# S5 input regrouping moved from a DRAM round trip on the sync queue to ScalarE copies across partition quadrants

A Trainium2 kernel in raw Bass, reviewed for correctness before it was run.

## The reference

~~~python
import math
import jax, jax.numpy as jnp
from jax import lax
import numpy as np
D_MODEL = 2048
BATCH = 1
SEQ = 256
DEPTH = 2
CHUNK = 64
N_MIXERS = 2
N_GDN_LAYERS = (DEPTH + 1) // 2
N_S5_LAYERS = DEPTH // 2
GDN_K_HEADS = 16
GDN_V_HEADS = 32
GDN_HEAD_K = 128
GDN_HEAD_V = 128
GDN_CONV = 4
GDN_KEY_DIM = GDN_K_HEADS * GDN_HEAD_K
GDN_VAL_DIM = GDN_V_HEADS * GDN_HEAD_V
GDN_CONV_DIM = 2 * GDN_KEY_DIM + GDN_VAL_DIM
GDN_PROJ_DIM = GDN_CONV_DIM + GDN_VAL_DIM + 2 * GDN_V_HEADS
S5_GROUP_CH = 16
S5_GROUPS = D_MODEL // S5_GROUP_CH
S5_STATE = 64
FF_DIM = 4 * D_MODEL
PLE_DIM = 256
NORM_EPS = 1e-6
L2_EPS = 1e-6
kernel_name = 'hybrid_gdn_s5_stream_encoder'
def rms_norm(x, g):
    xf = x.astype(jnp.float32)
    y = xf * lax.rsqrt(jnp.mean(xf * xf, axis=-1, keepdims=True) + NORM_EPS)
    return (y * g.astype(jnp.float32)).astype(x.dtype)
def l2_normalize(x):
    xf = x.astype(jnp.float32)
    return xf * lax.rsqrt(jnp.sum(xf * xf, axis=-1, keepdims=True) + L2_EPS)
def causal_depthwise_conv(x, w):
    k, c = w.shape
    return lax.conv_general_dilated(
        x, w[:, None, :].astype(x.dtype), window_strides=(1,), padding=[(k - 1, 0)],
        dimension_numbers=('NWC', 'WIO', 'NWC'), feature_group_count=c)
def gated_delta_rule_chunked(q, k, v, g, beta):
    bsz, seq, nh, dk = q.shape
    dv = v.shape[-1]
    nc = seq // CHUNK
    def to_chunks(t):
        return t.reshape(bsz, nc, CHUNK, nh, -1).transpose(0, 3, 1, 2, 4)
    q, k, v = to_chunks(q), to_chunks(k), to_chunks(v)
    g = to_chunks(g[..., None])[..., 0]
    beta = to_chunks(beta[..., None])[..., 0]
    gc = jnp.cumsum(g, axis=-1)
    idx = jnp.arange(CHUNK)
    causal = idx[:, None] >= idx[None, :]
    strict = idx[:, None] > idx[None, :]
    decay = jnp.where(causal, jnp.exp(jnp.minimum(gc[..., :, None] - gc[..., None, :], 0.0)), 0.0)
    kb = k * beta[..., None]
    m = jnp.where(strict, jnp.einsum('bhnid,bhnjd->bhnij', kb, k) * decay, 0.0)
    eye = jnp.eye(CHUNK, dtype=m.dtype)
    t_inv = lax.linalg.triangular_solve(eye + m, jnp.broadcast_to(eye, m.shape),
                                        left_side=True, lower=True, unit_diagonal=True)
    u = jnp.einsum('bhnij,bhnjd->bhnid', t_inv, v * beta[..., None])
    w = jnp.einsum('bhnij,bhnjd->bhnid', t_inv, kb * jnp.exp(gc)[..., None])
    qk = jnp.where(causal, jnp.einsum('bhnid,bhnjd->bhnij', q, k) * decay, 0.0)
    g_last = gc[..., -1]
    qg = q * jnp.exp(gc)[..., None]
    kd = k * jnp.exp(g_last[..., None] - gc)[..., None]
    def step(state, xs):
        qg_n, kd_n, w_n, u_n, qk_n, gl_n = xs
        v_new = u_n - jnp.einsum('bhck,bhkv->bhcv', w_n, state)
        o_n = (jnp.einsum('bhck,bhkv->bhcv', qg_n, state)
               + jnp.einsum('bhij,bhjv->bhiv', qk_n, v_new))
        state = state * jnp.exp(gl_n)[..., None, None] + jnp.einsum('bhck,bhcv->bhkv', kd_n, v_new)
        return state, o_n
    s0 = jnp.zeros((bsz, nh, dk, dv), jnp.float32)
    xs = tuple(jnp.moveaxis(t, 2, 0) for t in (qg, kd, w, u, qk, g_last))
    _, o = lax.scan(step, s0, xs)
    return o.transpose(1, 0, 3, 2, 4).reshape(bsz, seq, nh, dv)
def gdn_mixer(hn, w_in, conv_w, a_log, dt_bias, o_norm, w_out):
    bsz, seq, _ = hn.shape
    proj = hn @ w_in
    qkv = proj[..., :GDN_CONV_DIM]
    z = proj[..., GDN_CONV_DIM:GDN_CONV_DIM + GDN_VAL_DIM]
    b = proj[..., GDN_CONV_DIM + GDN_VAL_DIM:GDN_CONV_DIM + GDN_VAL_DIM + GDN_V_HEADS]
    a = proj[..., GDN_CONV_DIM + GDN_VAL_DIM + GDN_V_HEADS:]
    qkv = jax.nn.silu(causal_depthwise_conv(qkv, conv_w))
    q = qkv[..., :GDN_KEY_DIM].reshape(bsz, seq, GDN_K_HEADS, GDN_HEAD_K)
    k = qkv[..., GDN_KEY_DIM:2 * GDN_KEY_DIM].reshape(bsz, seq, GDN_K_HEADS, GDN_HEAD_K)
    v = qkv[..., 2 * GDN_KEY_DIM:].reshape(bsz, seq, GDN_V_HEADS, GDN_HEAD_V).astype(jnp.float32)
    rep = GDN_V_HEADS // GDN_K_HEADS
    q = jnp.repeat(l2_normalize(q), rep, axis=2) * (GDN_HEAD_K ** -0.5)
    k = jnp.repeat(l2_normalize(k), rep, axis=2)
    beta = jax.nn.sigmoid(b.astype(jnp.float32))
    g = -jnp.exp(a_log.astype(jnp.float32)) * jax.nn.softplus(a.astype(jnp.float32) + dt_bias.astype(jnp.float32))
    o = gated_delta_rule_chunked(q, k, v, g, beta)
    o = rms_norm(o, o_norm) * jax.nn.silu(z.reshape(bsz, seq, GDN_V_HEADS, GDN_HEAD_V).astype(jnp.float32))
    return o.reshape(bsz, seq, GDN_VAL_DIM).astype(hn.dtype) @ w_out
def s5_mixer(hn, w_in, lam_re, lam_im, log_step, b_re, b_im, c_re, c_im, d_skip, w_out):
    bsz, seq, _ = hn.shape
    u = (hn @ w_in).astype(jnp.float32)
    ug = u.reshape(bsz, seq, S5_GROUPS, S5_GROUP_CH).astype(jnp.complex64)
    lam = lax.complex(lam_re.astype(jnp.float32), lam_im.astype(jnp.float32))
    step = jnp.exp(log_step.astype(jnp.float32))[:, None]
    lam_bar = jnp.exp(lam * step)
    b_bar = lax.complex(b_re.astype(jnp.float32), b_im.astype(jnp.float32)) * ((lam_bar - 1.0) / lam)[..., None]
    bu = jnp.einsum('bsgc,gpc->bsgp', ug, b_bar)
    a = jnp.broadcast_to(lam_bar, bu.shape)
    def combine(left, right):
        a1, x1 = left
        a2, x2 = right
        return a1 * a2, a2 * x1 + x2
    _, states = lax.associative_scan(combine, (a, bu), axis=1)
    c = lax.complex(c_re.astype(jnp.float32), c_im.astype(jnp.float32))
    y = jnp.einsum('bsgp,gcp->bsgc', states, c).real.reshape(bsz, seq, D_MODEL)
    y = y + d_skip.astype(jnp.float32) * u
    h = jax.nn.gelu(y).astype(hn.dtype)
    vg = h @ w_out
    return vg[..., :D_MODEL] * jax.nn.sigmoid(vg[..., D_MODEL:])
def squared_relu_mlp(hn, w_up, w_down):
    return jnp.square(jax.nn.relu(hn @ w_up)) @ w_down
def setup_inputs(seed: int = 0) -> dict:
    key = jax.random.key(seed)
    ks = iter(jax.random.split(key, 40))
    def normal(shape, scale):
        return jax.random.normal(next(ks), shape, jnp.float32) * scale
    def gain(shape):
        return 1.0 + normal(shape, 0.02)
    x = normal((BATCH, SEQ, D_MODEL), 1.0)
    p = normal((DEPTH, BATCH, SEQ, PLE_DIM), 1.0)
    norm_mix = gain((DEPTH, D_MODEL))
    norm_mlp = gain((DEPTH, D_MODEL))
    norm_ple = gain((DEPTH, D_MODEL))
    norm_final = gain((D_MODEL,))
    gdn_w_in = normal((N_GDN_LAYERS, D_MODEL, GDN_PROJ_DIM), D_MODEL ** -0.5)
    gdn_conv_w = normal((N_GDN_LAYERS, GDN_CONV, GDN_CONV_DIM), GDN_CONV ** -0.5)
    gdn_a_log = jnp.log(jax.random.uniform(next(ks), (N_GDN_LAYERS, GDN_V_HEADS), jnp.float32, 1.0, 16.0))
    dt = jnp.exp(jax.random.uniform(next(ks), (N_GDN_LAYERS, GDN_V_HEADS), jnp.float32,
                                    math.log(1e-3), math.log(1e-1)))
    gdn_dt_bias = dt + jnp.log(-jnp.expm1(-dt))
    gdn_o_norm = gain((N_GDN_LAYERS, GDN_HEAD_V))
    gdn_w_out = normal((N_GDN_LAYERS, GDN_VAL_DIM, D_MODEL), GDN_VAL_DIM ** -0.5)
    s5_w_in = normal((N_S5_LAYERS, D_MODEL, D_MODEL), D_MODEL ** -0.5)
    n_idx = jnp.arange(S5_STATE, dtype=jnp.float32)
    s5_lam_re = -0.5 + normal((N_S5_LAYERS, S5_GROUPS, S5_STATE), 0.01)
    s5_lam_im = math.pi * n_idx + normal((N_S5_LAYERS, S5_GROUPS, S5_STATE), 0.01)
    s5_log_step = jax.random.uniform(next(ks), (N_S5_LAYERS, S5_GROUPS), jnp.float32,
                                     math.log(1e-3), math.log(1e-1))
    s5_b_re = normal((N_S5_LAYERS, S5_GROUPS, S5_STATE, S5_GROUP_CH), (2 * S5_GROUP_CH) ** -0.5)
    s5_b_im = normal((N_S5_LAYERS, S5_GROUPS, S5_STATE, S5_GROUP_CH), (2 * S5_GROUP_CH) ** -0.5)
    s5_c_re = normal((N_S5_LAYERS, S5_GROUPS, S5_GROUP_CH, S5_STATE), S5_STATE ** -0.5)
    s5_c_im = normal((N_S5_LAYERS, S5_GROUPS, S5_GROUP_CH, S5_STATE), S5_STATE ** -0.5)
    s5_d = normal((N_S5_LAYERS, D_MODEL), 1.0)
    s5_w_out = normal((N_S5_LAYERS, D_MODEL, 2 * D_MODEL), D_MODEL ** -0.5)
    mlp_w_up = normal((DEPTH, D_MODEL, FF_DIM), D_MODEL ** -0.5)
    mlp_w_down = normal((DEPTH, FF_DIM, D_MODEL), FF_DIM ** -0.5)
    ple_w_proj = normal((DEPTH, PLE_DIM, D_MODEL), PLE_DIM ** -0.5)
    ple_w_gate = normal((DEPTH, D_MODEL, D_MODEL), D_MODEL ** -0.5)
    return {'x': x, 'p': p, 'norm_mix': norm_mix, 'norm_mlp': norm_mlp, 'norm_ple': norm_ple,
            'norm_final': norm_final, 'gdn_w_in': gdn_w_in, 'gdn_conv_w': gdn_conv_w,
            'gdn_a_log': gdn_a_log, 'gdn_dt_bias': gdn_dt_bias, 'gdn_o_norm': gdn_o_norm,
            'gdn_w_out': gdn_w_out, 's5_w_in': s5_w_in, 's5_lam_re': s5_lam_re, 's5_lam_im': s5_lam_im,
            's5_log_step': s5_log_step, 's5_b_re': s5_b_re, 's5_b_im': s5_b_im, 's5_c_re': s5_c_re,
            's5_c_im': s5_c_im, 's5_d': s5_d, 's5_w_out': s5_w_out, 'mlp_w_up': mlp_w_up,
            'mlp_w_down': mlp_w_down, 'ple_w_proj': ple_w_proj, 'ple_w_gate': ple_w_gate}
def reference(x, p, norm_mix, norm_mlp, norm_ple, norm_final, gdn_w_in, gdn_conv_w, gdn_a_log,
              gdn_dt_bias, gdn_o_norm, gdn_w_out, s5_w_in, s5_lam_re, s5_lam_im, s5_log_step,
              s5_b_re, s5_b_im, s5_c_re, s5_c_im, s5_d, s5_w_out, mlp_w_up, mlp_w_down,
              ple_w_proj, ple_w_gate):
    h = x
    for i in range(DEPTH):
        j = i // N_MIXERS
        hn = rms_norm(h, norm_mix[i])
        if i % N_MIXERS == 0:
            mix = gdn_mixer(hn, gdn_w_in[j], gdn_conv_w[j], gdn_a_log[j], gdn_dt_bias[j],
                            gdn_o_norm[j], gdn_w_out[j])
        else:
            mix = s5_mixer(hn, s5_w_in[j], s5_lam_re[j], s5_lam_im[j], s5_log_step[j],
                           s5_b_re[j], s5_b_im[j], s5_c_re[j], s5_c_im[j], s5_d[j], s5_w_out[j])
        h = h + mix.astype(h.dtype)
        h = h + squared_relu_mlp(rms_norm(h, norm_mlp[i]), mlp_w_up[i], mlp_w_down[i]).astype(h.dtype)
        gate = jax.nn.sigmoid((rms_norm(h, norm_ple[i]) @ ple_w_gate[i]).astype(jnp.float32))
        h = h + (gate * (p[i] @ ple_w_proj[i]).astype(jnp.float32)).astype(h.dtype)
    return rms_norm(h, norm_final)
_drawn_inputs = setup_inputs
def setup_inputs(seed=0):
    import zlib
    import numpy as np
    out = dict(_drawn_inputs(seed))
    spreads = {}
    factors = {'norm_mix': 2.997,
     'norm_mlp': 2.721,
     'norm_ple': 64.0,
     'norm_final': 7.443,
     'gdn_o_norm': 4.522,
     's5_lam_re': 64.0,
     's5_lam_im': 25.416,
     's5_log_step': 29.608,
     's5_b_re': 35.664,
     's5_b_im': 35.736,
     's5_c_re': 35.952,
     's5_c_im': 34.84}
    for name, (base, spread) in spreads.items():
        noise = np.random.default_rng([zlib.crc32(name.encode()), seed]).standard_normal(out[name].shape)
        drawn = base * np.exp(spread * noise) if base else spread * noise
        out[name] = __import__('jax').numpy.asarray(drawn.astype(out[name].dtype))
    for name, factor in factors.items():
        out[name] = (out[name] * factor).astype(out[name].dtype)
    return out
~~~

## The kernel before

This version passed the check below.

Parts that the change does not touch are left out, as marked.

~~~python
import math
from contextlib import ExitStack
import concourse.bass as bass
from concourse import mybir
ALU = mybir.AluOpType
ACT = mybir.ActivationFunctionType
F32 = mybir.dt.float32
F32R = mybir.dt.float32r
def span(x, n):
    return slice(x, x + n) if isinstance(x, int) else bass.ds(x, n)
P = 128
NT = 256
D = 2048
KT = D // P
FF = 4 * D
KH = 16
QUARTERS = 4
QK = KT // QUARTERS
EPS = 1e-6
MAGIC = 12582912.0
C_ID, C_ONE, C_U, C_SAME, C_M16, C_L1, C_L2, C_HALF, C_T, C_PAR = 0, 128, 256, 384, 512, 640, 768, 896, 1152, 1408
C_EPS = 1414
V_MIX, V_MLP, V_PLE, V_FIN, V_D = 0, 32, 64, 96, 112
H_BETA, H_NGC, H_BHALF, H_BEXP, H_KD, H_COLS = 0, 4, 8, 12, 14, 16
GDN_CHUNKS = 6 * KH
OPENING = 3
LAM_PARAMS, N_PARAMS, SIDE_PARAMS = 4, 6, 10
UNITS = 32
TWO_PI_EXACT = 2 * math.pi
TWO_PI = 6.283185
PI_BELOW = 3.1415925
TP1, TP2 = 6.28125, 2029 / 2 ** 20
TP3 = 2 * math.pi - TP1 - TP2
class Sems:
    def __init__(self, nc, ctx):
        self._nc, self._ctx, self._made = nc, ctx, {}
    def __call__(self, name):
        if name not in self._made:
            self._made[name] = self._ctx.enter_context(self._nc.semaphore(name))
        return self._made[name]
def trunk(nc, t, out):
    with ExitStack() as ctx:
        S = Sems(nc, ctx)
        def sb(name, shape, dt=F32, scope=ctx):
            return scope.enter_context(nc.sbuf_tensor(name, shape, dt))
        bank = [ctx.enter_context(nc.psum_tensor(f"bank{i}", [P, 512], F32)) for i in range(8)]
# ... lines 47 to 108 left out
        T = [gs(f"T{i}", [P, 4, P]) for i in range(4)]
# ... lines 110 to 140 left out
        same_ch = sb("same_ch", [P, 64], F32, g5)
        sb("wp_stays", [P, 2, 2, P], F32, g5)
        b_pow = sb("b_pow", [P, 2, 2, 4, 32], F32, g5)
        c_pow = sb("c_pow", [P, 2, 2, 160], F32, g5)
        b_out = sb("b_out", [P, 512], F32, g5)
        r_out = sb("r_out", [P, 2, 2, 64], F32, g5)
        k_out = sb("k_out", [P, 224], F32, g5)
        powers = sb("powers", [P, 2, 4, 64], F32, g5)
        c_blk = sb("c_blk", [P, 2, 2, 64], F32, g5)
        d_blk = sb("d_blk", [P, 32], F32, g5)
        now = d_in[:, 8:32].rearrange("p (k a) -> p k a", a=2)
        g5.close()
        g6 = ExitStack()
        st = sb("st", [P, 4, 2, 64], F32, g6)
        x = sb("x", [P, 2, 2, 4, 64], F32, g6)
        x_sin = sb("x_sin", [P, 4, 2, 64], F32, g6)
        z5 = sb("z5", [P, 2, NT], F32, g6)
        uf = sb("uf", [P, 4, 4, 64], F32, g6)
        g6.close()
        gl = normed
        row_out = [raw[2 + g // 4][:, (g % 4) * 512:(g % 4 + 1) * 512] for g in range(8)]
        g2.close()
        h_dram = nc.dram_tensor("h_scratch", (P, KT, NT), F32, kind="Internal").ap()
        gc_dram = nc.dram_tensor("gc_scratch", (2, KH, 2 * P), F32, kind="Internal").ap()
        b_dram = nc.dram_tensor("b_scratch", (UNITS, P, 512), F32, kind="Internal").ap()
        c_dram = nc.dram_tensor("c_scratch", (UNITS, P, 4, P), F32, kind="Internal").ap()
        r_dram = nc.dram_tensor("r_scratch", (UNITS, P, 2, P), F32, kind="Internal").ap()
        k_dram = nc.dram_tensor("k_scratch", (UNITS * 64, 224), F32, kind="Internal").ap()
        u_dram = nc.dram_tensor("u_scratch", (KT, P, NT), F32, kind="Internal").ap()
        w_in_d = t["gdn_w_in"][0].rearrange("(kt p) n -> p kt n", p=P)
        split4 = "(c kt p) n -> c p kt n"
        w_gout_d = t["gdn_w_out"][0].rearrange(split4, p=P, c=2)
        w_up_d = [t["mlp_w_up"][l].rearrange("(kt p) n -> p kt n", p=P) for l in range(2)]
        w_down_d = [t["mlp_w_down"][l].rearrange(split4, p=P, c=4) for l in range(2)]
        w_gate_d = [t["ple_w_gate"][l].rearrange("(kt p) n -> p kt n", p=P) for l in range(2)]
        w_pp_d = [t["ple_w_proj"][l].rearrange("(kt p) n -> p kt n", p=P) for l in range(2)]
        w_s5i_d = t["s5_w_in"][0].rearrange("(kt p) n -> p kt n", p=P)
        w_s5o_d = t["s5_w_out"][0].rearrange("(kt p) n -> p kt n", p=P)
        plan, n0, t0 = {}, GDN_CHUNKS, GDN_CHUNKS
        shapes = [("gout", 8, 4, 2)]
        for l in range(2):
            if l == 1:
                shapes += [("s5in", 4, 4, 4), ("s5out", 8, 4, 4)]
            for hf in range(2):
                shapes += [(f"up{l}{hf}", 8, 4, 4), (f"down{l}{hf}", 8, 4, 2)]
            shapes += [(f"ple{l}", 4, 4, 4)]
        for name, rounds, chunks, tiles in shapes:
            plan[name] = (n0, t0, rounds, chunks, tiles)
            n0 += rounds * chunks
            t0 += rounds * tiles
        N_CHUNKS = n0
        def landed_before(n):
            if n < GDN_CHUNKS:
                return n // 3 + 1
            m = n - GDN_CHUNKS
            return m // 4 + 1 + (GDN_CHUNKS // 3 if m % 4 < 3 else 0)
        def raw_slot(n):
            return n % 3 if n < GDN_CHUNKS else (n - GDN_CHUNKS) % 4
        def gc_rows(r):
            at = gc_dram[:, r, :] if isinstance(r, int) else gc_dram[:, span(r, 1), :].rearrange("b o q -> b (o q)")
            return at.unsqueeze(0).to_broadcast([P, 2, 2 * P])
        def load(sp, slot, src, split_done):
            if split_done is not None:
                sp.wait_ge(S("lo_ready"), split_done)
            sp.dma_start(raw[slot][:, :].rearrange("p (k n) -> p k n", k=KT), src).then_inc(S(f"raw_landed{slot}"), 16)
        def split_hi(eng, n, q, slot, landed, reused=True, par=None, later=0):
            if q == 0:
# ... lines 208 to 271 left out
        def norm_scale(eng, k):
            eng.wait_ge(S("rms_root"), k + 1)
            eng.reciprocal(rms[:, :], rms[:, :]).then_inc(S("rms_ready"), 1)
            eng.wait_ge(S("rms_ready"), k + 1)
        def s5_rounds(eng, tile):
            for j in range(4):
                tile(0, j)
# ... lines 279 to 281 left out
            for j in range(4):
                tile(3, j)
        def ahead(i, j, d):
            return not isinstance(i, int) or 0 <= 4 * i + j + d < KT
        norm_of, h_done, upd = {}, {}, 0
# ... lines 287 to 294 left out
        K_FINAL, H_FINAL = k, upd
# ... lines 296 to 304 left out
        def idx(x, n=1):
            return slice(x, x + n) if isinstance(x, int) else bass.ds(x, n)
        def one_of(d, v):
            return d[v] if isinstance(v, int) else d[bass.ds(v, 1)][0]
        def s5_weights(eng, m):
            n0 = plan["s5in"][0]
            if m < KT:
                src = w_s5i_d[:, :, m * P:(m + 1) * P]
            else:
                j = m - KT
                src = w_s5o_d[:, :, (j % 2) * D + (j // 2) * P:(j % 2) * D + (j // 2 + 1) * P]
            load(eng, m % 4, src, 4 * (n0 + m) - 12)
        block = ctx.enter_context(nc.Block())
        @block.sync
        def _(sp):
# ... lines 320 to 334 left out
                        sp.wait_ge(S("dec_ready"), r + 1)
                        sp.dma_start(gcr[:, :, :].rearrange("p (b h) q -> p b (h q)", b=2),
                                     gc_rows(r + 1)).then_inc(S("gcr_in"), 16)
                    load(sp, (4 + c) % 3, w_in_d[:, :, span(r * step + base, P)], 24 * r + 4 * (c + 2))
            for c in range(2):
                n = GDN_CHUNKS - 2 + c
                col = 8192 + 256 * (KH - 1) + P * c
                load(sp, n % 3, w_in_d[:, :, col:col + P], 4 * (n - 2))
            def gout_src(i, j):
                return w_gout_d[j % 2][:, :, span(i * 256 + (j // 2) * P, P)] if not isinstance(i, int) else \
                    w_gout_d[j % 2][:, :, (2 * i + j // 2) * P:(2 * i + j // 2 + 1) * P]
            for j in range(4):
                n = GDN_CHUNKS + j
                if j == 3:
                    sp.wait_ge(S("mid_lo"), 1 + KH)
                    sp.wait_ge(S("h_saved"), 16)
                    sp.dma_start(h[:, :, :], h_dram).then_inc(S("h_loaded"), 16)
                load(sp, j, gout_src(0, j), 4 * (n - 2))
            def s5_parameters(v):
                if not isinstance(v, int) or v:
                    sp.wait_ge(S("spread"), v)
                for ri, nm in enumerate(("re", "im")):
                    sp.dma_start(b_in[:, ri, :, :], one_of(t[f"s5_b_{nm}"][0].rearrange(
                        "(c r g) p e -> c (g p) r e", g=2, r=2), v)).then_inc(S("bc_in"), 16)
                    sp.dma_start(c_in[0:64, ri, :], one_of(t[f"s5_c_{nm}"][0].rearrange(
                        "(c g) e p -> c (g e) p", g=4), v)).then_inc(S("bc_in"), 16)
                sp.dma_start(d_in[0:64, 0:1], one_of(t["s5_d"][0].rearrange("(c p o) -> c p o", p=64, o=1), v),
                             allow_slow_non_contiguous=True).then_inc(S("bc_in"), 16)
            def store_u(ct, j):
                sp.wait_ge(S("u_ready"), ct + 1)
                sp.dma_start(one_of(u_dram, ct), u[:, j % 2, :, :].rearrange("p t c -> p (t c)")).then_inc(S("u_saved"), 16)
            def load_uf(ct, j):
                if not isinstance(ct, int) or ct >= 4:
                    sp.wait_ge(S("y_done"), ct - 3)
                sp.wait_ge(S("u_saved"), ct * 16 + 16)
                src = one_of(u_dram, ct).rearrange("(a g) (t c) -> t g a c", g=32, t=4)
                for back in range(4):
                    sp.dma_start(uf[32 * back:32 * back + 32, j % 4, :, :], src[3 - back]).then_inc(S(f"u_in{j % 4}"), 16)
            def s5_tile(i, j):
                ct = i * 4 + j
                if ahead(i, j, 2):
                    store_u(ct + 2, j)
                    load_uf(ct + 2, j + 2)
            def sub_loads(name, i, j):
                n0 = plan[name][0]
                col = lambda step, off: span(i * step + off, P) if not isinstance(i, int) else slice(i * step + off, i * step + off + P)
                if name == "gout":
                    src = gout_src(i, j)
                elif name[:2] == "up":
                    src = w_up_d[int(name[2])][:, :, col(512, int(name[3]) * 4096 + j * P)]
                elif name[:4] == "down":
                    src = w_down_d[int(name[4])][2 * int(name[5]) + j % 2][:, :, col(256, (j // 2) * P)]
                elif name[:3] == "ple":
                    l = int(name[3])
                    src = w_gate_d[l][:, :, col(512, j * P)]
                elif name == "s5in":
                    src = w_s5i_d[:, :, col(512, j * P)]
                else:
                    src = w_s5o_d[:, :, col(256, (j % 2) * D + (j // 2) * P)]
                load(sp, j, src, i * 16 + (4 * (n0 + j) - (12 if name != "gout" else 8)))
                if name[:3] == "ple":
                    if l or not isinstance(i, int) or j >= 2:
                        sp.wait_ge(S("projected"), i * 4 + (16 * l + j - 1))
                    sp.dma_start(wp[:, j % 2, :, :], w_pp_d[l][:, :, col(512, j * P)]).then_inc(S(f"wp_in{j % 2}"), 16)
                if name in unit_of and j == 2:
                    s5_parameters(i + unit_of[name])
            for name, (n0, t0, rounds, chunks, tiles) in plan.items():
                first = 0
                if name == "ple0":
                    first = 1
                    for j in range(4):
                        sub_loads(name, 0, j)
                        if j == 1:
                            sp.wait_ge(S("C_ready"), UNITS)
                            sp.dma_start(pn[:, :, :], t["p"][0][0].rearrange("(b p) e -> p b e", p=P)).then_inc(S("p_in"), 16)
                if name == "s5in":
                    for j in range(4):
                        sub_loads(name, 0, j)
                    sp.wait_ge(S("b_saved"), 32 * UNITS)
                    sp.wait_ge(S("c_saved"), 16 * UNITS)
                    sp.wait_ge(S("k_saved"), 16 * UNITS)
                    for m in (4, 5):
                        s5_weights(sp, m)
                    for ct in range(2):
                        store_u(ct, ct)
                        load_uf(ct, ct)
                    s5_rounds(sp, s5_tile)
                    continue
                if name in ("gout", "s5out"):
                    first = 1
                with sp.Fori(first, rounds) as i:
                    for j in range(4):
                        sub_loads(name, i, j)
                if name == "s5out":
                    sp.wait_ge(S("s5_lo"), 1 + KT)
                    sp.dma_start(pn[:, :, :], t["p"][1][0].rearrange("(b p) e -> p b e", p=P)).then_inc(S("p_in"), 16)
            for i in range(8):
                sp.wait_ge(S("row_ready"), i + 1)
                sp.dma_start(out[0].rearrange("(b p) d -> b p d", p=P)[i % 2][:, (i // 2) * 512:(i // 2 + 1) * 512],
                             row_out[i]).then_inc(S(f"stored{i % 2}"), 16)
            for a in range(2):
                sp.wait_ge(S(f"stored{a}"), 64)
        @block.tensor
        def _(pe):
            for name in ("sq_summed", "sq_summed"):
                pe.sem_inc(S(name), 1)
            def turn_x(src, again):
                for g in range(8):
                    bk = (C, Dk, E, F)[g % 4]
                    if g >= 4:
                        pe.wait_ge(*((S("h0_ready"), g - 3) if again else (S("act_ready0"), 2 * (g - 4) + 2)))
                    for a in range(2):
                        for b in range(2):
                            mm = pe.transpose(bk[:, a * NT + b * P:a * NT + (b + 1) * P],
                                              src[:, b, (2 * g + a) * P:(2 * g + a + 1) * P], ident)
                    mm.then_inc(S("x_turned"), 1)
            pe.wait_ge(S("lam_in"), 16 * LAM_PARAMS)
# ... lines 452 to 631 left out
                    for b in range(2):
                        mm = pe.transpose(E[:, e * NT + b * P:e * NT + (b + 1) * P], pn[:, b, e * P:(e + 1) * P], ident)
                mm.then_inc(S("p_turned"), 1)
            def turn_c(v):
                pe.wait_ge(S("c_spread"), v + 1)
                if not isinstance(v, int) or v:
                    pe.wait_ge(S("c_copied"), v)
                for e in range(2):
                    mm = pe.transpose(A[:, e * P:(e + 1) * P], c_blk[:, e, :, :].rearrange("p g q -> p (g q)"), ident)
                mm.then_inc(S("c_turned"), 1)
            def turn_b_and_kernel(v):
                pe.wait_ge(S("B_ready"), v + 1)
                if not isinstance(v, int) or v:
                    pe.wait_ge(S("b_copied"), v)
                for a in range(2):
                    for ri in range(2):
                        mm = pe.transpose(C[:, (2 * a + ri) * P:(2 * a + ri + 1) * P],
                                          b_pow[:, a, ri, :, :].rearrange("p t q -> p (t q)"), ident)
                mm.then_inc(S("b_turned"), 1)
                pe.wait_ge(S("C_ready"), v + 1)
                if not isinstance(v, int) or v:
                    pe.wait_ge(S("k_copied"), v)
                for a in range(2):
                    for ri in range(2):
                        mm = pe.matmul(Dk[32 * a:32 * a + 32, 0:P], b_pow[:, a, ri, 0, :], c_pow[:, a, ri, 0:P],
                                       start=(ri == 0), stop=(ri == 1))
                mm.then_inc(S("k_done"), 1)
            def state_inputs(ct, i, j):
                pe.wait_ge(S(f"u_in{j}"), i * 64 + 64)
                pe.wait_ge(S(f"b_in{j % 2}"), i * 32 + 16 * (j // 2 + 1))
                if ahead(i, j, -2):
                    pe.wait_ge(S("rotated_in"), ct - 1)
                for a in range(4):
                    for ri in range(2):
                        mm = pe.matmul((A, B)[j % 2][:, (2 * a + ri) * 64:(2 * a + ri + 1) * 64], m_b[:, j % 2, a, ri, :],
                                       uf[:, j, a, :], start=True, stop=True)
                mm.then_inc(S("v_done"), 1)
            def outputs(ct, i, j):
                pe.wait_ge(S(f"c_in{j % 2}"), i * 160 + 80 * (j // 2 + 1))
                pe.wait_ge(S("x_ready"), ct + 1)
                if not isinstance(ct, int) or ct >= 2:
                    pe.wait_ge(S("z_ready"), ct - 1)
                for a in range(4):
                    dst = (C, Dk)[j % 2][:, a * 64:(a + 1) * 64]
                    later = (C, Dk)[j % 2][:, a * 64 + 1:(a + 1) * 64]
                    pe.matmul(dst, m_t[:, j % 2, a, :], uf[:, j, a, :], start=True, stop=False)
                    pe.matmul(later, m_c[:, j % 2, a, 0, :], x[:, j % 2, 0, a, 0:63], start=False, stop=False)
                    mm = pe.matmul(later, m_c[:, j % 2, a, 1, :], x[:, j % 2, 1, a, 0:63], start=False, stop=True)
                mm.then_inc(S("y_done"), 1)
            def by_channel(ct, j):
                pe.wait_ge(S("z_ready"), ct + 1)
                if not isinstance(ct, int) or ct >= 2:
                    pe.wait_ge(S("s5_lo"), ct)
                for t_ in range(4):
                    for a in range(4):
                        mm = pe.matmul((E, F)[j % 2][32 * a:32 * a + 32, t_ * 64:(t_ + 1) * 64], ident[:, 32 * t_:32 * t_ + 32],
                                       z5[:, j % 2, a * 64:(a + 1) * 64], start=True, stop=True)
# ... lines 689 to 695 left out
            def s5_in_tile(i, j):
# ... lines 697 to 699 left out
                for q in range(QUARTERS):
                    if ahead(i, j, 3):
                        multiply(pe, ct + (n0 + 3), q, (j + 1) % 2, (j + 1) % 2, act, tile_free=ct + (t0 + 2) if q == 0 else None)
                    elif q < 2:
                        s5_out_early(*((0, 0), (0, 1), (1, 0), (1, 1), (0, 2), (1, 2))[2 * (j - 1) + q])
                    if q == 0 and ahead(i, j, -1):
                        outputs(ct - 1, *back_one(i, j))
                    if q == 1 and ahead(i, j, -2):
                        by_channel(ct - 2, j)
            for name, (n0, t0, rounds, chunks, tiles) in plan.items():
# ... lines 710 to 713 left out
                if name == "s5in":
# ... lines 715 to 719 left out
                    for c in (1, 2):
                        for q in range(QUARTERS):
                            multiply(pe, n0 + c, q, c % 2, c % 2, act, tile_free=t0 + c - 1 if q == 0 else None)
                    s5_rounds(pe, s5_in_tile)
                    outputs(KT - 1, 3, 3)
                    for ct in (KT - 2, KT - 1):
# ... lines 726 to 780 left out
        def _(se):
# ... lines 782 to 784 left out
            def link(ins):
# ... lines 786 to 788 left out
                return ins
            def A_(dst, src, f=ACT.Copy, **kw):
                return se.activation(dst, src, f, **kw)
            params = [(rows[0:64, 3, :], t["s5_lam_re"][0].rearrange("(q g) p -> q (g p)", g=2), "lam_in"),
                      (rows[64:128, 3, :], t["s5_lam_im"][0].rearrange("(q g) p -> q (g p)", g=2), "lam_in"),
# ... lines 794 to 799 left out
                      (rows[112:128, 0, :], t["s5_d"][0].rearrange("(k p) -> k p", p=P), "params_in")]
            for dst, src, name in params:
                se.dma_start(dst, src, allow_slow_non_contiguous=dst.shape[-1] == 1).then_inc(S(name), 16)
            se.wait_ge(S("vectors_turned"), 1)
            link(A_(cf[:, 0:2, :].rearrange("p a b -> p (a b)"), F[:, 0:P]))
# ... lines 805 to 854 left out
            A_(ga[:, 11, :], ga[:, 11, :], ACT.Exp).then_inc(S("setup_functions"), 1)
            def gate_tanh(n, par, src, ready, v_ready, first=False):
                se.wait_ge(S(ready), v_ready)
                if not first:
                    se.wait_ge(S("gated"), n - 1)
                A_(tanh[:, par, :], src, ACT.Tanh, scale=0.5).then_inc(S("tanh_ready"), 1)
            fl = lambda a: a[:, :, :].rearrange("p m q -> p (m q)")
            def squares(r, gated):
# ... lines 863 to 1003 left out
            def head(r, last):
                for s in range(24):
                    ahead = {0: (0,), 1: (2,), 2: (3,), 3: (), 17: (17, 18, 19), 18: (), 19: ()}
                    def split(s_):
                        if s_ >= 8 and last:
# ... lines 1009 to 1013 left out
                        else:
                            split_hi(se, 6 * r + m, q, m % 3, 2 * r + m // 3 + 1, par=m % 2)
                    for s_ in ahead.get(s, (s,)):
                        split(s_)
                    if s in (10, 13):
# ... lines 1019 to 1062 left out
            def unit_out(v):
# ... lines 1064 to 1071 left out
                se.wait_ge(S("C_ready"), v + 1)
                se.dma_start(one_of(c_dram, v), c_pow[:, :, :, 32:160].rearrange("p a r q -> p (a r) q")).then_inc(S("c_saved"), 16)
                se.wait_ge(S("b_copied"), v + 1)
                se.dma_start(one_of(b_dram, v), b_out[:, :]).then_inc(S("b_saved"), 16)
            def kernel_out(v):
                se.wait_ge(S("K_ready"), v + 1)
# ... lines 1078 to 1085 left out
            def rotations(v):
                se.wait_ge(S("turns_ready"), v + 1)
                if not isinstance(v, int) or v:
                    se.wait_ge(S("b_saved"), v * 32)
                fl2 = lambda a: a.rearrange("p a n -> p (a n)")
                A_(fl2(r_out[:, 0, :, :]), fl2(chunk_turns[:, :, :]), ACT.Abs).then_inc(S("turn_sized"), 1)
                A_(fl2(r_out[:, 1, :, :]), fl2(chunk_turns[:, :, :]), ACT.Sin, scale=TWO_PI)
                se.wait_ge(S("turn_sized"), v + 1)
                A_(fl2(r_out[:, 0, :, :]), fl2(r_out[:, 0, :, :]), ACT.Sin, scale=-TWO_PI,
                   bias=tcol[:, 5:6]).then_inc(S("rot_made"), 1)
                se.wait_ge(S("rot_made"), v + 1)
                se.dma_start(one_of(r_dram, v), r_out[:, :, :, :].rearrange("p s a n -> p s (a n)")).then_inc(S("b_saved"), 16)
            def s5_unit(i, name, j):
                v = i + unit_of[name]
                if j == 0 and (not isinstance(v, int) or v):
                    unit_out(v - 1)
                if j == 1:
                    c_turned_out(v)
                if j == 2:
                    rotations(v)
                    if not isinstance(v, int) or v:
                        kernel_out(v - 1)
            def gelu(step, ct, j):
                if step == 0:
                    se.wait_ge(S("y_done"), ct + 1)
                    if not isinstance(ct, int) or ct:
                        se.wait_ge(S("z_ready"), ct)
                    A_(gl[:, 0, :], (C, Dk)[j % 2][:, 0:NT], ACT.Square, scale=math.sqrt(0.044715)).then_inc(S("gelu_sq"), 1)
                elif step == 1:
                    se.wait_ge(S("gelu_arg"), ct + 1)
                    A_(gl[:, 0, :], gl[:, 1, :], ACT.Tanh, scale=math.sqrt(2 / math.pi)).then_inc(S("gelu_tanh"), 1)
            def s5_hi(ct, i, j):
                se.wait_ge(S("z_turned"), ct + 1)
                A_(mid[:, idx(ct), 0:NT].rearrange("p o (c t) -> p (o c) t", t=4), (E, F)[j % 2][:, 0:NT].rearrange("p (t c) -> p c t", t=4),
                   scale=0.5).then_inc(S("s5_hi"), 1)
            def back(i, j, d):
                return (i, j - d) if j >= d else (i - 1, j - d + 4)
            def s5_tile(i, j):
                n0, t0 = plan["s5in"][0:2]
                ct = i * 4 + j
                if ahead(i, j, 2):
                    half_copy(se, ct + (n0 + 3), ct + (t0 + 2), j % 2)
                if ct + 6 < KT + 4:
                    s5_weights(se, ct + 6)
                for q in range(QUARTERS):
                    if ahead(i, j, 2):
                        split_hi(se, ct + (n0 + 4), q, j, i + landed_before(n0 + j + 4), par=j % 2)
                    if q == 2 and ahead(i, j, -1):
                        gelu(0, ct - 1, (j + 3) % 4)
                if ahead(i, j, -1):
                    gelu(1, ct - 1, (j + 3) % 4)
                if ahead(i, j, -2):
                    s5_hi(ct - 2, *back(i, j, 2))
            for name, (n0, t0, rounds, chunks, tiles) in plan.items():
                last_phase = name == list(plan)[-1]
                if name[:3] == "ple":
                    l = int(name[3])
                    if l:
                        se.wait_ge(S("p_turned"), 2)
                        A_(pT[:, :, :].rearrange("p e n -> p (e n)"), E[:, :]).then_inc(S("pT_ready"), 1)
                if name == "s5in":
                    with se.Fori(0, KT // 2) as i:
                        for a in range(2):
                            norm_hi(se, i * 2 + a, gain_of[name])
                    norm_root(se, norm_of[name])
                    for c in (1, 2, 3):
                        for q in range(QUARTERS):
                            split_hi(se, n0 + c, q, c, landed_before(n0 + c), par=c % 2)
                        if c < 3:
                            half_copy(se, n0 + c, t0 + c - 1, c - 1)
                    for ct in range(KT):
                        s5_tile(ct // 4, ct % 4)
                    for step in range(2):
                        gelu(step, KT - 1, 3)
                    for j in (2, 3):
                        s5_hi(12 + j, 3, j)
                    continue
                full = rounds - 1 if last_phase else rounds
                def product_round(i):
                    for j in range(4):
                        splits(i, name, j)
                        if name in norm_of and j == 0 and isinstance(i, int):
                            norm_root(se, norm_of[name])
                        if name == "ple0" and j == 0 and isinstance(i, int):
                            se.wait_ge(S("p_turned"), 1)
                            A_(pT[:, :, :].rearrange("p e n -> p (e n)"), E[:, :]).then_inc(S("pT_ready"), 1)
                            unit_out(UNITS - 1)
                        if name == "ple0" and j == 2 and isinstance(i, int):
                            kernel_out(UNITS - 1)
                        if name in unit_of:
                            s5_unit(i, name, j)
                        if tiles == 4 or j % 2:
                            tile_post(name, i, j, j if tiles == 4 else j // 2)
                if name == "up00":
                    se.wait_ge(S("t_in"), 16)
                product_round(0)
                with se.Fori(1, full) as i:
# ... lines 1183 to 1195 left out
        def _(gp):
# ... lines 1197 to 1209 left out
            assert len(side) == SIDE_PARAMS
            for dst, src in side:
                gp.dma_start(dst, src, allow_slow_non_contiguous=dst.shape[-1] == 1).then_inc(S("side_in"), 16)
            gp.wait_ge(S("gc_turned_out"), 1)
            gp.dma_start(gc_dram.rearrange("b i q -> (b i q)").rearrange("(k p) -> k p", p=P),
# ... lines 1215 to 1222 left out
            TT = gp.tensor_tensor
# ... lines 1224 to 1228 left out
            UNIT_STEPS = 16
# ... lines 1230 to 1258 left out
            BASE = done[0]
# ... lines 1260 to 1342 left out
            def load_r(ct, j):
                for h in range(2):
                    gp.dma_start(m_r[:, j % 2, :, 2 * h:2 * h + 2, :].rearrange("p s a n -> p s (a n)"),
                                 one_of(r_dram, ct * 2 + h)).then_inc(S(f"r_in{j % 2}"), 16)
            def load_c(ct, j):
                gp.dma_start(m_c[:, j % 2, :, :, :].rearrange("p (h a) r q -> p h (a r q)", h=2),
                             c_dram[idx(ct * 2, 2)].rearrange("h p x q -> p h (x q)")).then_inc(S(f"c_in{j % 2}"), 16)
                rows_ = k_dram[idx(ct * P, P)].rearrange("(a g) k -> g a k", g=32)
                for back in range(4):
                    gp.dma_start(m_t[32 * back:32 * back + 32, j % 2, :, :],
                                 rows_[:, :, 32 * back:32 * back + P]).then_inc(S(f"c_in{j % 2}"), 16)
            gp.wait_ge(S("b_saved"), 32 * UNITS)
            gp.wait_ge(S("c_saved"), 16 * UNITS)
# ... lines 1356 to 1361 left out
            gp.wait_ge(S("h_updated"), 1 + h_done["s5in"])
            def s5_tile(i, j):
                ct = i * 4 + j
                a = j % 2
                if ahead(i, j, -1):
                    gp.wait_ge(S("x_ready"), ct)
                gp.wait_ge(S("scanned"), ct + 1)
# ... lines 1369 to 1371 left out
                gp.wait_ge(S("x_turned_by_cos"), ct + 1)
                if ahead(i, j, -1):
                    gp.wait_ge(S("y_done"), ct)
                gp.tensor_tensor(x[:, a, 0, :, :], x_cos[:, :, 0, :], x_sin[:, :, 1, :], ALU.subtract)
                gp.tensor_tensor(x[:, a, 1, :, :], x_cos[:, :, 1, :], x_sin[:, :, 0, :], ALU.add).then_inc(S("x_ready"), 1)
                if ahead(i, j, 2):
                    load_b(ct + 2, i, j)
                    load_r(ct + 2, j)
                if ahead(i, j, 1):
                    load_c(ct + 1, j + 1)
            s5_rounds(gp, s5_tile)
        @block.vector
        def _(ve):
# ... lines 1385 to 1391 left out
            TT, TS, STT = ve.tensor_tensor, ve.tensor_scalar, ve.scalar_tensor_tensor
# ... lines 1393 to 1693 left out
                    ve.wait_ge(S("h_updated"), 1 + i * 2 + (h_done[name] + tj))
                    sum_halves(ve, tau, a, summed[:, a, :])
                    ve.wait_ge(S("acc_freed"), tau + 1)
                    hv = h[:, span(i * 2 + tj, 1), :]
                    TT(hv, hv, summed[:, a, :], ALU.add).then_inc(S("h_updated"), 1)
                if name in feeds and feeds[name][1] is not None and (name != "s5out" or j % 2):
                    norm_lo(ve, feeds[name][0], i * 2 + j // 2, feeds[name][1])
                    norm_add(ve, feeds[name][0], i * 2 + j // 2)
                if name[:3] == "ple" and not (isinstance(i, int) and i * 4 + j < 2):
                    norm_add(ve, feeds[name][0], i * 4 + (j - 1))
            def gelu(step, ct, j):
                if step == 0:
                    ve.wait_ge(S("gelu_sq"), ct + 1)
                    STT(gl[:, 1, :], gl[:, 0, :], 1.0, (C, Dk)[j % 2][:, 0:NT], ALU.add, ALU.mult).then_inc(S("gelu_arg"), 1)
                else:
                    ve.wait_ge(S("gelu_tanh"), ct + 1)
                    if not isinstance(ct, int) or ct >= 2:
                        ve.wait_ge(S("z_turned"), ct - 1)
                    STT(z5[:, j % 2, :], gl[:, 0, :], 1.0, (C, Dk)[j % 2][:, 0:NT], ALU.add, ALU.mult).then_inc(S("z_ready"), 1)
            def s5_lo(ct, j):
                ve.wait_ge(S("s5_hi"), ct + 1)
                tok = lambda a: a.rearrange("p o (c t) -> p (o c) t", t=4)
                STT(tok(mid[:, idx(ct), NT:2 * NT]), (E, F)[j % 2][:, 0:NT].rearrange("p (t c) -> p c t", t=4), 0.5, tok(mid[:, idx(ct), 0:NT]).bitcast(F32), ALU.mult,
                    ALU.subtract).then_inc(S("s5_lo"), 1)
            def input_ready(ct, tau, par):
                sum_halves(ve, tau, par, summed[:, par, :])
                ve.wait_ge(S("acc_freed"), tau + 1)
                if not isinstance(ct, int) or ct >= 2:
                    ve.wait_ge(S("u_saved"), ct * 16 - 16)
                by_turn = lambda a: a.rearrange("p (c t) -> p t c", t=4)
                TT(u[:, par, :, :], by_turn(summed[:, par, :]), by_turn(rms[:, :]), ALU.mult).then_inc(S("u_ready"), 1)
            def s5_tile(i, j):
                n0, t0 = plan["s5in"][0:2]
                ct = i * 4 + j
                a = j % 2
                split = lambda q: split_lo(ve, ct + (n0 + 4), q, j, j % 2) if ahead(i, j, 2) else None
                cos, sin = (m_r[:, a, k, :, :].unsqueeze(2).to_broadcast([P, 4, 2, 64]) for k in range(2))
                if ahead(i, j, 2):
                    input_ready(ct + 2, ct + (t0 + 2), j % 2)
                split(0)
                ve.wait_ge(S("v_done"), ct + 1)
                ve.wait_ge(S(f"r_in{a}"), i * 64 + 32 * (j // 2 + 1))
                V = (A, B)[a][:, :].rearrange("p (a r c) -> p a r c", a=4, r=2)
                TT(in_cos[:, :, :, :], V, cos, ALU.mult)
                TT(in_sin[:, :, :, :], V, sin, ALU.mult).then_inc(S("rotated_in"), 1)
                split(1)
                ve.wait_ge(S("rotated_in"), ct + 1)
                if ahead(i, j, -1):
                    ve.wait_ge(S("st_read"), ct)
                TT(st[:, :, 0, :], in_cos[:, :, 0, :], in_sin[:, :, 1, :], ALU.add)
                TT(st[:, :, 1, :], in_cos[:, :, 1, :], in_sin[:, :, 0, :], ALU.subtract).then_inc(S("st_ready"), 1)
                split(2)
                ve.wait_ge(S("st_ready"), ct + 1)
                for pr in range(4):
                    decay = s5v[:, 0, idx(ct * 4 + pr)].to_broadcast([P, 64])
                    for e in range(2):
                        last = ve.tensor_tensor_scan(st[:, pr, e, :], decay, st[:, pr, e, :], 0.0, ALU.mult, ALU.add)
                last.then_inc(S("scanned"), 1)
                split(3)
                ve.wait_ge(S("scanned"), ct + 1)
                if ahead(i, j, -1):
                    ve.wait_ge(S("x_ready"), ct)
                TT(x_cos[:, :, :, :], st[:, :, :, :], cos, ALU.mult).then_inc(S("x_turned_by_cos"), 1)
                if ahead(i, j, -1):
                    gelu(0, ct - 1, (j + 3) % 4)
                    gelu(1, ct - 1, (j + 3) % 4)
                if ahead(i, j, -2):
                    s5_lo(ct - 2, (j + 2) % 4)
            def splits(i, name, j):
# ... lines 1763 to 1767 left out
            for name, (n0, t0, rounds, chunks, tiles) in plan.items():
# ... lines 1769 to 1773 left out
                if name == "s5in":
# ... lines 1775 to 1779 left out
                    for c in (1, 2, 3):
                        for q in range(QUARTERS):
                            split_lo(ve, n0 + c, q, c, c % 2)
                        if c < 3:
                            input_ready(c - 1, t0 + c - 1, c - 1)
                    s5_rounds(ve, s5_tile)
                    for step in range(2):
                        gelu(step, KT - 1, 3)
# ... lines 1788 to 1812 left out
_INS = ["x", "p", "norm_mix", "norm_mlp", "norm_ple", "norm_final", "gdn_w_in", "gdn_conv_w", "gdn_a_log",
# ... lines 1814 to 1828 left out
def kernel(**inputs):
# ... lines 1830 to 1835 left out
    for name in _INS + ["constants"]:
        a = _constants() if name == "constants" else _np.ascontiguousarray(inputs[name])
        arrays[f"in_{name}_dram"] = a
        tensors[name] = nc.dram_tensor(f"in_{name}_dram", a.shape, _mybir.dt.from_np(a.dtype), kind="ExternalInput").ap()
    out = nc.dram_tensor("out_0_dram", (1, NT, D), _mybir.dt.float32, kind="ExternalOutput").ap()
# ... lines 1841 to 1844 left out
~~~

## The change

The S5 phase needs each projected input tile `u` rearranged so that four time steps of 32 channels sit stacked on the partitions of `uf`. The earlier version stored `u` to a DRAM scratch and read it back with four strided DMAs per tile. This version lets ScalarE copy the sixteen 32-partition blocks directly from `u` to `uf` in SBUF. The copies are interleaved with the weight splitting, and one semaphore, `u_in`, is raised four times per tile. It drops the scratch tensor, two DMA latencies per tile and the sync engine's S5 loop.

~~~diff
--- before.py
+++ after.py
@@ -165,9 +165,8 @@
         b_dram = nc.dram_tensor("b_scratch", (UNITS, P, 512), F32, kind="Internal").ap()
         c_dram = nc.dram_tensor("c_scratch", (UNITS, P, 4, P), F32, kind="Internal").ap()
         r_dram = nc.dram_tensor("r_scratch", (UNITS, P, 2, P), F32, kind="Internal").ap()
         k_dram = nc.dram_tensor("k_scratch", (UNITS * 64, 224), F32, kind="Internal").ap()
-        u_dram = nc.dram_tensor("u_scratch", (KT, P, NT), F32, kind="Internal").ap()
         w_in_d = t["gdn_w_in"][0].rearrange("(kt p) n -> p kt n", p=P)
         split4 = "(c kt p) n -> c p kt n"
         w_gout_d = t["gdn_w_out"][0].rearrange(split4, p=P, c=2)
         w_up_d = [t["mlp_w_up"][l].rearrange("(kt p) n -> p kt n", p=P) for l in range(2)]
@@ -359,23 +358,8 @@
                     sp.dma_start(c_in[0:64, ri, :], one_of(t[f"s5_c_{nm}"][0].rearrange(
                         "(c g) e p -> c (g e) p", g=4), v)).then_inc(S("bc_in"), 16)
                 sp.dma_start(d_in[0:64, 0:1], one_of(t["s5_d"][0].rearrange("(c p o) -> c p o", p=64, o=1), v),
                              allow_slow_non_contiguous=True).then_inc(S("bc_in"), 16)
-            def store_u(ct, j):
-                sp.wait_ge(S("u_ready"), ct + 1)
-                sp.dma_start(one_of(u_dram, ct), u[:, j % 2, :, :].rearrange("p t c -> p (t c)")).then_inc(S("u_saved"), 16)
-            def load_uf(ct, j):
-                if not isinstance(ct, int) or ct >= 4:
-                    sp.wait_ge(S("y_done"), ct - 3)
-                sp.wait_ge(S("u_saved"), ct * 16 + 16)
-                src = one_of(u_dram, ct).rearrange("(a g) (t c) -> t g a c", g=32, t=4)
-                for back in range(4):
-                    sp.dma_start(uf[32 * back:32 * back + 32, j % 4, :, :], src[3 - back]).then_inc(S(f"u_in{j % 4}"), 16)
-            def s5_tile(i, j):
-                ct = i * 4 + j
-                if ahead(i, j, 2):
-                    store_u(ct + 2, j)
-                    load_uf(ct + 2, j + 2)
             def sub_loads(name, i, j):
                 n0 = plan[name][0]
                 col = lambda step, off: span(i * step + off, P) if not isinstance(i, int) else slice(i * step + off, i * step + off + P)
                 if name == "gout":
@@ -414,12 +398,8 @@
                     sp.wait_ge(S("c_saved"), 16 * UNITS)
                     sp.wait_ge(S("k_saved"), 16 * UNITS)
                     for m in (4, 5):
                         s5_weights(sp, m)
-                    for ct in range(2):
-                        store_u(ct, ct)
-                        load_uf(ct, ct)
-                    s5_rounds(sp, s5_tile)
                     continue
                 if name in ("gout", "s5out"):
                     first = 1
                 with sp.Fori(first, rounds) as i:
@@ -656,9 +636,9 @@
                         mm = pe.matmul(Dk[32 * a:32 * a + 32, 0:P], b_pow[:, a, ri, 0, :], c_pow[:, a, ri, 0:P],
                                        start=(ri == 0), stop=(ri == 1))
                 mm.then_inc(S("k_done"), 1)
             def state_inputs(ct, i, j):
-                pe.wait_ge(S(f"u_in{j}"), i * 64 + 64)
+                pe.wait_ge(S("u_in"), ct * 4 + 4)
                 pe.wait_ge(S(f"b_in{j % 2}"), i * 32 + 16 * (j // 2 + 1))
                 if ahead(i, j, -2):
                     pe.wait_ge(S("rotated_in"), ct - 1)
                 for a in range(4):
@@ -1113,8 +1093,16 @@
                     A_(gl[:, 0, :], (C, Dk)[j % 2][:, 0:NT], ACT.Square, scale=math.sqrt(0.044715)).then_inc(S("gelu_sq"), 1)
                 elif step == 1:
                     se.wait_ge(S("gelu_arg"), ct + 1)
                     A_(gl[:, 0, :], gl[:, 1, :], ACT.Tanh, scale=math.sqrt(2 / math.pi)).then_inc(S("gelu_tanh"), 1)
+            def regroup(ct, back):
+                if back == 0:
+                    se.wait_ge(S("u_ready"), ct + 1)
+                    if ct >= 4:
+                        se.wait_ge(S("y_done"), ct - 3)
+                for a in range(4):
+                    mm = A_(uf[32 * back:32 * back + 32, ct % 4, a, :], u[32 * a:32 * a + 32, ct % 2, 3 - back, :])
+                mm.then_inc(S("u_in"), 1)
             def s5_hi(ct, i, j):
                 se.wait_ge(S("z_turned"), ct + 1)
                 A_(mid[:, idx(ct), 0:NT].rearrange("p o (c t) -> p (o c) t", t=4), (E, F)[j % 2][:, 0:NT].rearrange("p (t c) -> p c t", t=4),
                    scale=0.5).then_inc(S("s5_hi"), 1)
@@ -1129,8 +1117,9 @@
                     s5_weights(se, ct + 6)
                 for q in range(QUARTERS):
                     if ahead(i, j, 2):
                         split_hi(se, ct + (n0 + 4), q, j, i + landed_before(n0 + j + 4), par=j % 2)
+                        regroup(ct + 2, q)
                     if q == 2 and ahead(i, j, -1):
                         gelu(0, ct - 1, (j + 3) % 4)
                 if ahead(i, j, -1):
                     gelu(1, ct - 1, (j + 3) % 4)
@@ -1150,8 +1139,11 @@
                     norm_root(se, norm_of[name])
                     for c in (1, 2, 3):
                         for q in range(QUARTERS):
                             split_hi(se, n0 + c, q, c, landed_before(n0 + c), par=c % 2)
+                        if c > 1:
+                            for place in range(4):
+                                regroup(c - 2, place)
                         if c < 3:
                             half_copy(se, n0 + c, t0 + c - 1, c - 1)
                     for ct in range(KT):
                         s5_tile(ct // 4, ct % 4)
@@ -1718,9 +1710,9 @@
             def input_ready(ct, tau, par):
                 sum_halves(ve, tau, par, summed[:, par, :])
                 ve.wait_ge(S("acc_freed"), tau + 1)
                 if not isinstance(ct, int) or ct >= 2:
-                    ve.wait_ge(S("u_saved"), ct * 16 - 16)
+                    ve.wait_ge(S("u_in"), ct * 4 - 4)
                 by_turn = lambda a: a.rearrange("p (c t) -> p t c", t=4)
                 TT(u[:, par, :, :], by_turn(summed[:, par, :]), by_turn(rms[:, :]), ALU.mult).then_inc(S("u_ready"), 1)
             def s5_tile(i, j):
                 n0, t0 = plan["s5in"][0:2]
~~~

## The check

The check is the build for the chip, then a run in the instruction-level simulator with its race detector on. The run must end, and the outputs must be finite and agree with the reference within bounds. The ways it can end:

A. it passes
B. a data race: two accesses to the same memory (SBUF, PSUM or DRAM) that nothing orders, a PSUM bank conflict among them
C. a semaphore race: a wait that different increments can meet, or an increment or clear that is not ordered with a wait and can change what the wait sees
D. deadlock or hang: instructions wait on each other for ever, whether the build finds the cycle, the simulator stops, or the run times out
E. NaN or inf turns up in an output or on the way
F. wrong values: finite, but they differ from the reference by more than the check allows
G. a read of memory that was never written or still holds another tile's data, or an access out of bounds
H. the build refuses the kernel: no space, an operand or instruction that the hardware rules do not allow, or a check of the builder such as low-precision accumulation
I. the chip stops the program with an error

## The review, before the run

**Index mapping: safe.** The old path gave `uf[32*back+g, slot, a, c] = u[32*a+g, t=3-back, c]`. The new `A_(uf[32 * back:32 * back + 32, ct % 4, a, :], u[32 * a:32 * a + 32, ct % 2, 3 - back, :])` gives the same. Both sides are [32, 64] fp32 with unit step and start on a quadrant. `ct` is a Python int on ScalarE, so `ct % 4` and `ct >= 4` are static.

**Semaphore counts: safe.** Each tile adds 4 to `u_in`, always from ScalarE and in order.
- PE waits for `ct * 4 + 4`, which is the end of `regroup(ct)`.
- VectorE waits for `ct * 4 - 4` before rewriting `u[:, par]`, which is the end of `regroup(ct-2)`, the last reader of that half.
- Tiles 0 and 1 are regrouped in the prologue. Tiles 2 to 15 come from `ahead(i, j, 2)` with ct 0 to 13. The total is 64.

**Reuse of `uf` slots: safe.** `regroup(ct, 0)` waits for `y_done >= ct-3`, so `outputs(ct-4)`, the last reader of the slot, is done.

**Deadlock: none found.**
- `regroup(0)` needs `u_ready` 1. That needs `half_copy` of tile t0, which ScalarE issued at c=1.
- `regroup(1)` needs `half_copy` of t0+1, which is issued at c=2.
- In `s5_tile(T)`, `regroup(T+2, 0)` needs VectorE's `input_ready(T+2)`. That needs the `half_copy` at the top of the same ScalarE tile and `u_in >= 4(T+1)`, which was reached in tile T-2.
- Its `y_done >= T-1` is weaker than the existing wait in `gelu(0, T-1)`.

**Sync queue running ahead: safe.** Without `s5_rounds`, it reaches the `s5out` loads early. `load` still waits for `lo_ready` at 4(n-3), and the `pn` load still waits for `s5_lo`.

**Least trusted: the memory under `uf`.** `g5` is closed and `g6` is opened at once, so the `g6` tensors lie over the `g5` ones.
- In floats per partition from `same_ch`, `k_out` is 2496–2720, `r_out` 2240–2496 and `b_out` 1728–2240.
- In `g6`, `st` 512, `x` 1024, `x_sin` 512 and `z5` 512 put `uf` at 2560–3584.
- Slot 0 is 2560–2816, over columns 64–223 of `k_out`.
- If hidden `g5` tensors precede `same_ch`, slots 0 and 1 slide onto `r_out`, `b_out` or `c_pow`. These are also sources of outgoing DMAs.

The old writer of `uf` was the sync queue. It issued `load_uf` only after `sp.wait_ge(S("b_saved"), 32 * UNITS)`, `c_saved` and `k_saved`. Those waits remain on the sync queue, but the writer is now ScalarE.

placeholder No visible ScalarE line afterwards waits for their completion. Issuing a DMA does not order its read before a later ScalarE write. The Trainium skill page "DMA: Bandwidth & Descriptors" says only the full completion count gives that order.

Indirect order was looked for:
- Weights m=4 and 5 are loaded after the sync engine's waits. `split_hi` of chunk 4 therefore covers `regroup(2)` and later.
- `regroup(0)` and `regroup(1)` follow only chunks 2 and 3, whose loads come before those waits.
- Their `u_ready` comes from VectorE's sum of PE products, which does not visibly depend on the GpSimd loads that wait for the saves.
- PE's `b_in` wait comes later, in `state_inputs`.

The last `k_out` read and the first `uf` writes therefore appear unordered, although they are far apart in time. A hidden wait in the omitted VectorE or PE prologue would close this.

`z5`, `st` and `x` stay ordered, through the GpSimd waits and `v_done`/`y_done`.

**Numerics:** an fp32 Copy does not change the values.

Chances: A 30, B 58, C 2, D 3, E 1, F 2, G 1, H 3, I 0.

Forecast: B

## The result

The version failed with a data race.

~~~text
RaceCondition: Single-core race (core 0)
WRITE(uf) without proper synchronization with prior op READ(c_pow) that updates c_saved to 512, but this WRITE only waited on c_saved >= 496. The prior op is SDMA packets on HWDGE queue of Activation (qActDynamicHW) engines 0,1,2,3,4,5,6,7,8,9,10,11,12,13,14,15 (#134 on engine 0).
Prior Instruction I-9487 : ACT DMACopy wait:S[C_ready]>=32 out=[dt.float32@c_scratch_set+2031616:[[128, 512], [1, 1], [1, 128]]] in=[dt.float32@c_pow_set+32:[[640, 128], [160, 4], [1, 128]]] queue=qActDynamicHW mode=Copy oob_is_err=True cce_op=AluOpType.bypass single_packet=False ant_dge_precooked=False  update:S[c_saved]+=16
Current Instruction I-9823 : ACT Activation wait:S[u_ready]>=1 out=[dt.float32@uf_set:[[1024, 32], [1, 64]]] in=[dt.float32@u_set+192:[[512, 32], [1, 64]], 0, 1, 0] func=ActivationFunctionType.Copy 
~~~

## The repair

A later version passed the same check. Against the failing version:

~~~diff
--- before.py
+++ after.py
@@ -1090,18 +1090,22 @@
                     se.wait_ge(S("y_done"), ct + 1)
                     if not isinstance(ct, int) or ct:
                         se.wait_ge(S("z_ready"), ct)
                     A_(gl[:, 0, :], (C, Dk)[j % 2][:, 0:NT], ACT.Square, scale=math.sqrt(0.044715)).then_inc(S("gelu_sq"), 1)
                 elif step == 1:
                     se.wait_ge(S("gelu_arg"), ct + 1)
                     A_(gl[:, 0, :], gl[:, 1, :], ACT.Tanh, scale=math.sqrt(2 / math.pi)).then_inc(S("gelu_tanh"), 1)
             def regroup(ct, back):
                 if back == 0:
+                    if ct == 0:
+                        se.wait_ge(S("b_saved"), 32 * UNITS)
+                        se.wait_ge(S("c_saved"), 16 * UNITS)
+                        se.wait_ge(S("k_saved"), 16 * UNITS)
                     se.wait_ge(S("u_ready"), ct + 1)
                     if ct >= 4:
                         se.wait_ge(S("y_done"), ct - 3)
                 for a in range(4):
                     mm = A_(uf[32 * back:32 * back + 32, ct % 4, a, :], u[32 * a:32 * a + 32, ct % 2, 3 - back, :])
                 mm.then_inc(S("u_in"), 1)
             def s5_hi(ct, i, j):
                 se.wait_ge(S("z_turned"), ct + 1)
                 A_(mid[:, idx(ct), 0:NT].rearrange("p o (c t) -> p (o c) t", t=4), (E, F)[j % 2][:, 0:NT].rearrange("p (t c) -> p c t", t=4),
~~~

## Why

**The two accesses.** The prior operation writes `c_scratch_set+2031616`. One unit of `c_scratch` holds 128 × 4 × 128 = 65536 floats, and 31 × 65536 = 2031616. It is therefore the store of the last unit, v = 31, which ScalarE issues by `unit_out(UNITS - 1)` in `ple0`. It raises `c_saved` to 32 × 16 = 512.

The current instruction reads `u_set+192` and writes `uf_set` at offset 0, 64 columns on 32 partitions. Offset 192 is `3 - back` = 3 with `back` = 0, in half 0 of `u`. It waits on `u_ready` >= 1. That is `regroup(0, 0)` with `a` = 0, the first write of `uf` in the program.

**Why they touch the same bytes.** `g5.close()` is followed by `g6 = ExitStack()`, so `uf` is laid over the `g5` tensors, and the message says `c_pow` is one it meets. Counted from `same_ch`, `c_pow` covers floats 1088–1728; counted from the start of `g6`, `uf` starts at 2560. If tensors are simply stacked, left-out `g5` tensors must come first and take more than 832 floats. Lines 110 to 140 would show this.

**Why nothing orders them.** ScalarE issues both, the DMA first. Issuing a DMA starts it but does not finish it. Its source is known to be free when the full count arrives, and ScalarE had established only 496, which is 31 stores. That value probably comes from a wait before `c_pow` is overwritten for unit 31. The wait itself is not printed.

Before the change the writer of `uf` was the sync queue. It issued `load_uf` after `sp.wait_ge(S("c_saved"), 16 * UNITS)` and its two companions. The change moved the writer to ScalarE and left those waits on the sync queue. In the printed code they first reach ScalarE through chunk 4's weights, which the sync queue loads after them. Chunk 4's `split_hi` precedes `regroup(2, 0)`, so in the printed code tiles 0 and 1 are regrouped without the order.

**The repair.** Under `if ct == 0`, ahead of the first copy, ScalarE now waits for all three totals. `se.wait_ge(S("c_saved"), 16 * UNITS)` is 512, the count in the message, and it removes the reported pair. ScalarE runs in order, so one wait before the first `uf` write covers all later ones. This is a cure: the old bytes are known to have been read before they are overwritten.

It adds no cycle in the printed code. The `c_saved` and `b_saved` stores stand earlier in ScalarE's own stream, and the sync queue already waited for the same three totals.

**The other two waits.** The message does not call for `b_saved` or `k_saved`. They cover `b_out`, `r_out` and `k_out`, which follow `c_pow` in the same scope. If tensors are simply stacked and more than 832 floats come first, `b_out` may lie under slots 0 and 1, while `r_out` starts above 3072 and `k_out` above 3328, so they can meet only slot 2 or later, where chunk 4 already carries the order. `rotations` shows ScalarE waiting for `b_saved` only up to v × 32, which is 992 of 1024 for the last unit. Whether a repair with the `c_saved` line alone would pass is not run. The run stopped at its first race and the full layout is not printed.

The index mapping, the `u_in` counts and the sync engine's removed loop are unchanged by the repair.

## On a chip

Nothing on the chip would order the two either: the Trainium skill page "DMA: Bandwidth & Descriptors" says that only the full completion count shows a DMA's data has landed. If the last store were still reading, values of `u` could go into `c_scratch` for unit 31 and give wrong outputs without an error. In the code the store is issued in `ple0`, long before the first regroup, so in practice it would very likely have finished; no chip run is shown.

## The review in hindsight

The forecast of B was right, and so was the cause. The deciding step was to ask what the old writer of `uf` had waited for: "Those waits remain on the sync queue, but the writer is now ScalarE." The review then looked for an indirect order. It found that chunk 4 covers `regroup(2)` and later but not the first two tiles, and the tool stopped at `regroup(0, 0)`.

One real flaw is the partner named at the end: "The last `k_out` read and the first `uf` writes therefore appear unordered". That rests on `same_ch` being the first tensor of `g5`. The tool names `c_pow`, which the review had listed for the case that hidden tensors come first. The layout lines are left out, so the partner could not be fixed by reading.

## What to carry to other kernels

When a change moves the writing of a buffer from one engine or queue to another, list every wait the old writer had passed, including those that guarded earlier tenants of the same memory. Each that still guards the buffer must hold for the new writer before the first write it guards. A wait that stays on the old queue protects the new writer only from the point where some later dependency carries it across. Issuing a DMA gives the engine no order against that DMA's reads; the full completion count gives it, once it reaches the engine by its own wait or through a chain of waits from an engine that waited for it.
